# A change to a kernel

A Trainium2 kernel in Tile. Each change is traced through the code before it is run; then its result is given, and at the end why.

## The inputs

From the reference program:

~~~python
D_MODEL = 1024
BATCH = 1
SEQ = 512
DEPTH = 2
HEAD_DIM = 64
ATTN_SCALE = HEAD_DIM ** -0.5
ROPE_THETA = 10000.0
Q_BLOCK = 128
NEG_INF = -1e30
NORM_EPS = 1e-6
A_HEADS = D_MODEL // (4 * HEAD_DIM)
A_KV_HEADS = max(1, A_HEADS // 2)
A_WINDOW = 128
B_HEADS = D_MODEL // (4 * HEAD_DIM)
B_KV_HEADS = 1
CMP_STRIDE = 16
CMP_LEN = 2 * CMP_STRIDE
CMP_HIDDEN = 4 * HEAD_DIM
SLC_LEN = 64
SLC_TOPK = 16
NSA_WINDOW = 512
SLC_FORCED_SCORE = 1e9
C_HEAD_DIM = 128
C_HEADS = D_MODEL // (2 * C_HEAD_DIM)
CONV_WIDTH = 4
GDN_CHUNK = 64
D_FF_RAW = -(-8 * D_MODEL // 3)
D_FF = -(-D_FF_RAW // 256) * 256
A_Q = A_HEADS * HEAD_DIM
A_KV = A_KV_HEADS * HEAD_DIM
B_Q = B_HEADS * HEAD_DIM
B_KV = B_KV_HEADS * HEAD_DIM
B_GATES = 3 * B_HEADS
C_QK = C_HEADS * C_HEAD_DIM
MIX_WIDTH = A_Q + B_Q + C_QK
IN_SPLITS = (A_Q, A_KV, A_KV, B_Q, B_KV, B_KV, B_KV, B_KV, B_KV, B_KV, B_GATES, 3 * C_QK, C_QK, C_HEADS, C_HEADS)
IN_WIDTH = sum(IN_SPLITS)
_drawn_inputs = setup_inputs
def setup_inputs(seed: int = 0) -> dict:
    key = jax.random.key(seed)
    ks = jax.random.split(key, 24)
    f32 = jnp.float32
    L, D = DEPTH, D_MODEL
    cmp_in = CMP_LEN * HEAD_DIM
    def nrm(k, shape, scale):
        return jax.random.normal(k, shape, f32) * scale
    dt = jnp.exp(jax.random.uniform(ks[16], (L, C_HEADS), f32, math.log(1e-3), math.log(1e-1)))
    return {
        'x': nrm(ks[0], (BATCH, SEQ, D), 1.0),
        'c': nrm(ks[1], (BATCH, D), 1.0),
        'norm_mix': 1.0 + nrm(ks[2], (L, D), 0.1),
        'norm_ffn': 1.0 + nrm(ks[3], (L, D), 0.1),
        'ada_w': nrm(ks[4], (L, D, 6 * D), 0.5 * D ** -0.5),
        'ada_b': nrm(ks[5], (L, 6 * D), 0.01),
        'w_in': nrm(ks[6], (L, D, IN_WIDTH), D ** -0.5),
        'attn_sinks': nrm(ks[7], (L, A_HEADS), 1.0),
        'cmp_k_w1': nrm(ks[8], (L, cmp_in, CMP_HIDDEN), cmp_in ** -0.5),
        'cmp_k_w2': nrm(ks[9], (L, CMP_HIDDEN, HEAD_DIM), CMP_HIDDEN ** -0.5),
        'cmp_v_w1': nrm(ks[10], (L, cmp_in, CMP_HIDDEN), cmp_in ** -0.5),
        'cmp_v_w2': nrm(ks[11], (L, CMP_HIDDEN, HEAD_DIM), CMP_HIDDEN ** -0.5),
        'cmp_pe_k': nrm(ks[12], (L, CMP_LEN, HEAD_DIM), 0.1),
        'cmp_pe_v': nrm(ks[13], (L, CMP_LEN, HEAD_DIM), 0.1),
        'gdn_conv_w': nrm(ks[14], (L, CONV_WIDTH, 3 * C_QK), CONV_WIDTH ** -0.5),
        'gdn_A_log': jnp.log(jax.random.uniform(ks[15], (L, C_HEADS), f32, 1.0, 16.0)),
        'gdn_dt_bias': dt + jnp.log(-jnp.expm1(-dt)),
        'gdn_norm': 1.0 + nrm(ks[17], (L, C_HEAD_DIM), 0.1),
        'w_out': nrm(ks[18], (L, MIX_WIDTH, D), MIX_WIDTH ** -0.5),
        'w_gate_up': nrm(ks[19], (L, D, 2 * D_FF), D ** -0.5),
        'w_down': nrm(ks[20], (L, D_FF, D), D_FF ** -0.5),
        'final_norm': 1.0 + nrm(ks[21], (D,), 0.1),
    }
def setup_inputs(seed=0):
    import zlib
    import numpy as np
    out = dict(_drawn_inputs(seed))
    spreads = {}
    factors = {'ada_b': 3.952,
     'attn_sinks': 33.305,
     'cmp_k_w1': 5.295,
     'cmp_k_w2': 5.023,
     'cmp_pe_k': 8.0,
     'cmp_pe_v': 8.0,
     'gdn_A_log': 3.808,
     'gdn_norm': 3.222}
    for name, (base, spread) in spreads.items():
        noise = np.random.default_rng([zlib.crc32(name.encode()), seed]).standard_normal(out[name].shape)
        drawn = base * np.exp(spread * noise) if base else spread * noise
        out[name] = jnp.asarray(drawn.astype(out[name].dtype))
    for name, factor in factors.items():
        out[name] = (out[name] * factor).astype(out[name].dtype)
    return out
~~~

## The kernel

This version passes the check below. Parts that the changes do not touch are left out, as marked.

~~~python
from contextlib import ExitStack
import numpy as np
import concourse.bass as bass
import concourse.tile as tile
from concourse import mybir
F32 = mybir.dt.float32
F32R = mybir.dt.float32r
AF = mybir.ActivationFunctionType
OP = mybir.AluOpType
AX = mybir.AxisListType
PSUM = bass.MemoryType.PSUM
D = 1024
S = 512
DEPTH = 2
NK = 8
NB = 4
NH = 4
HD = 64
CD = 128
D_FF = 2816
NF = D_FF // 128
NCMP = 31
CMPW = 32
EPS = 1e-6
NEG = -1e30
SCALE = HD ** -0.5
AQ, AK, AV, BQ, BKC, BKS, BVS, BKW, BVW, CQKV, CZ, CAB = (
    0, 256, 384, 512, 768, 896, 960, 1024, 1088, 1164, 2700, 3212)
_CONST = {}
def _consts():
# ... lines 31 to 55 left out
    low = (j % 32 >= 16).astype(f)
    parts["half"] = np.concatenate([1 - low, low], axis=1)
    parts["corner"] = low * (np.arange(32)[None, :] < 16).astype(f)
    parts["cos"] = np.concatenate([cos] * 4, axis=0)
    parts["sin"] = np.concatenate([-sin, sin, -sin, sin], axis=0)
    parts["eye16"] = np.broadcast_to(np.eye(16, dtype=f).reshape(1, 256), (128, 256))
    at, cols = {}, 0
    for name, a in parts.items():
        at[name] = (cols, a.shape[1])
        cols += a.shape[1]
    return np.ascontiguousarray(np.concatenate(list(parts.values()), axis=1)), at
CONSTS, CONST_AT = _consts()
def trunk(ctx, tc, I, out, dbg=None):
    nc = tc.nc
    V, A, G, T = nc.vector, nc.scalar, nc.gpsimd, nc.tensor
    dbg = dbg or {}
    cp = ctx.enter_context(tc.tile_pool(name="cp", bufs=1))
    xp = ctx.enter_context(tc.tile_pool(name="xp", bufs=1))
    b8 = ctx.enter_context(tc.tile_pool(name="b8", bufs=1))
    wr = ctx.enter_context(tc.tile_pool(name="wr", bufs=2))
    wp = ctx.enter_context(tc.tile_pool(name="wp", bufs=2))
    c8 = ctx.enter_context(tc.tile_pool(name="c8", bufs=1))
    ab = ctx.enter_context(tc.tile_pool(name="ab", bufs=3))
    s2 = ctx.enter_context(tc.tile_pool(name="s2", bufs=16))
    sm = ctx.enter_context(tc.tile_pool(name="sm", bufs=1))
    ps = ctx.enter_context(tc.tile_pool(name="ps", bufs=3, space=PSUM))
    BANKS = dict(mm=2, gd=2, tp=2, po=2)
    def P(tag, name):
        return ps.tile([128, 512], F32, tag=tag, name=name, bufs=BANKS[tag])
    SLOTS = dict(u=6, g=4, vn=1, st=1, pt=2)
    SLOT_OF = dict(ssq="st", vn="vn", st="st", ptt="pt", ee="pt")
    for n in ("gsq", "dt", "td", "pq", "p64", "osq", "kd"):
        SLOT_OF[n] = "g"
    def S2(name, dt=F32):
        tag = SLOT_OF.get(name, "u")
        return s2.tile([128, 512], dt, tag=tag, name=name, bufs=SLOTS[tag])
    def B8(tag, name, shape=(128, 4, 512), dt=F32):
        n = int(np.prod(shape[1:]))
        t = b8.tile([128, 2048], dt, tag=tag, name=name)
        t = t[:, :n]
        if len(shape) == 3:
            t = t.rearrange("p (a b) -> p a b", a=shape[1])
        return t
    def small(name, n, bufs=2):
        return sm.tile([128, n], F32, tag=name, name=name, bufs=bufs)
    def mm(o, l, r, start=True, stop=True):
        return T.matmul(o, l, r, start=start, stop=stop)
    def view4(t):
        return t.rearrange("p (a b) -> p a b", a=4)
    cst = cp.tile([128, CONST_AT["eye16"][0]], F32, name="cst")
    def const(name):
        a, n = CONST_AT[name]
        return cst[:, a:a + n]
    ident = const("ident")
    nv = 113 + 8
    vrow = [S2(f"vrow{l}") for l in range(DEPTH)]
    vcol = [cp.tile([128, nv], F32, name=f"vcol{l}") for l in range(DEPTH)]
    mods = [cp.tile([128, 48], F32, name=f"mods{l}") for l in range(DEPTH)]
    na = [cp.tile([128, 8], F32, name=f"na{i}") for i in range(2 * DEPTH)]
    hsc = cp.tile([128, DEPTH, 12], F32, name="hsc")
    mhalf = cp.tile([128, 16], F32, name="mhalf")
    onesd = cp.tile([128, 2], F32, name="onesd")
    scol = cp.tile([128, 8], F32, name="scol")
    cst_ = [cp.tile([128, 128], F32, name=f"cs{j}") for j in range(2)]
    xws = [cp.tile([128, 2, 4, 32], F32, name=f"xw{j}") for j in range(2)]
    kc = cp.tile([128, 64], F32, name="kc")
    vcb = cp.tile([128, 2, 128], F32, name="vcb")
    for t in cst_ + xws + [kc, vcb]:
        G.memset(t, 0.0)
    def rows(ap, n):
        return ap.rearrange("(r c) -> r c", c=128)[:n]
    nc.sync.dma_start(cst[:, 0:128], I["consts"][:, 0:128])
    nc.sync.dma_start(vrow[0][113:121, :128], rows(I["c"][0], 8))
    def load_vrows(l):
        v = vrow[l]
        nc.sync.dma_start(v[0:8, :128], rows(I["norm_mix"][l], 8))
        nc.sync.dma_start(v[8:16, :128], rows(I["norm_ffn"][l], 8))
        nc.sync.dma_start(v[16:64, :128], rows(I["ada_b"][l], 48))
        nc.sync.dma_start(v[64:112, :128], I["gdn_conv_w"][l].rearrange("w (r c) -> (w r) c", c=128))
        nc.sync.dma_start(v[112:113, :128], rows(I["gdn_norm"][l], 1))
    load_vrows(0)
    xin = [B8(f"q{2 + j}", f"xin{j}", (128, 2, 1024)) for j in range(2)]
    for j in range(2):
        nc.sync.dma_start(xin[j], I["x"][0, 256 * j:256 * j + 256].rearrange("(b p) c -> p b c", p=128))
    V.memset(mhalf, -0.5)
    V.memset(onesd, 1.0 / D)
    def turn_vrows(l, n):
        p = P("tp", "pv")
        T.transpose(p[:, :n], vrow[l][0:n, :128], ident[0:n, 0:n])
        V.tensor_copy(vcol[l][:, :n], p[:, :n])
    turn_vrows(0, 121)
    A.activation(scol, vcol[0][:, 113:121], AF.Silu)
    def ada_raw():
        return wr.tile([128, 4, 512], F32, tag="wraw", name="araw")
    def ada_raw3():
        ada_raw3.n = 1 - getattr(ada_raw3, "n", 1)
        return B8(f"q{ada_raw3.n}", "araw3")
    def ada_raw2():
        return ab.tile([128, 2, 512], F32, tag="ab", name="araw2")
    def ada(l, m, halves=(0, 1), tile_=ada_raw, eng=G):
        for half in halves:
            c0 = m * D + half * 512
            c = m * 8 + half * 4
            k = 0
            acc = None
            while k < NK:
                raw = tile_()
                nk = raw.shape[1]
                nc.sync.dma_start(raw, I["ada_w"][l, k * 128:(k + nk) * 128, c0:c0 + 512]
                                  .rearrange("(k p) c -> p k c", p=128))
                for kk in range(nk):
                    t = raw[:, kk]
                    if tile_ is ada_raw:
                        if k == 0:
                            acc = S2("acc")
                        o = acc
                    else:
                        o = t
                    if eng is V and k:
                        V.scalar_tensor_tensor(o, t, scol[:, k:k + 1], acc, op0=OP.mult, op1=OP.add)
                    elif eng is V:
                        V.tensor_scalar(o, t, scol[:, 0:1], None, op0=OP.mult)
                    elif k:
                        A.activation(t, t, AF.Copy, scale=scol[:, k:k + 1])
                        G.tensor_tensor(o, t, acc, op=OP.add)
                    else:
                        A.activation(o, t, AF.Copy, scale=scol[:, 0:1])
                    acc = o
                    k += 1
                yield
            p = P("tp", "pada")
            for j in range(4):
                T.transpose(p[:, j * 128:j * 128 + 128], acc[:, j * 128:j * 128 + 128], ident)
            V.tensor_reduce(mods[l][:, c:c + 4], view4(p), axis=AX.X, op=OP.add)
            V.tensor_add(mods[l][:, c:c + 4], mods[l][:, c:c + 4], vcol[l][:, 16 + c:20 + c])
            if m in (1, 4):
                i = 2 * l + (m == 4)
                g = (0 if m == 1 else 8) + half * 4
                V.scalar_tensor_tensor(na[i][:, half * 4:half * 4 + 4], mods[l][:, c:c + 4], 1.0, vcol[l][:, g:g + 4],
                                       op0=OP.add, op1=OP.mult)
    def run(g):
        for _ in g:
            pass
    HALF = (slice(0, 256), slice(256, 512))
    class Norm:
        def __init__(self, a, b, tags):
            self.a, self.b, self.tags = a, b, tags
            self.pre, self.ssq = None, S2("ssq")
        def add(self, k, sl=slice(0, 512), eng=V):
            if k == 0:
                A.activation(self.ssq[:, sl], xt[k][:, sl], AF.Square)
                return
            sq = S2("sq")
            A.activation(sq[:, sl], xt[k][:, sl], AF.Square)
            eng.tensor_tensor(self.ssq[:, sl], self.ssq[:, sl], sq[:, sl], op=OP.add)
        def stat(self, i):
            p = P("tp", "pstat")
            for b in range(2):
                mm(p[:, b:b + 1], self.ssq[:, i * 256 + b * 128:i * 256 + b * 128 + 128], onesd[:, 0:1])
            ms = small("ms", 2)
            V.tensor_scalar(ms, p[:, 0:2], EPS, None, op0=OP.add)
            rs = small("rs", 2)
            G.tensor_tensor(rs, ms, mhalf[:, 0:2], op=OP.pow)
            pb = P("po", "pbc")[:, 0:256]
            for b in range(2):
                mm(pb[:, b * 128:b * 128 + 128], rs[:, b:b + 1].to_broadcast([128, 128]), ident)
            return pb
        def finish(self, i):
            if i == 0:
                self.h = [B8(t, n, dt=F32R) for t, n in zip(self.tags, ("hh0", "hl0", "hh1", "hl1"))]
            sl, pb = HALF[i], self.pre[i] if self.pre else self.stat(i)
            for k in range(NK):
                yield
                hi, lo = (t[:, k % 4, sl] for t in self.h[2 * (k // 4):2 * (k // 4) + 2])
                t = S2("ht")[:, 0:256]
                bk = self.b[:, k:k + 1]
                V.scalar_tensor_tensor(t, xt[k][:, sl], self.a[:, k:k + 1], pb, op0=OP.mult, op1=OP.mult)
                if k % 2:
                    A.activation(t, t, AF.Identity, bias=bk)
                    A.activation(hi, t, AF.Copy)
                    G.tensor_tensor(lo, t, hi.bitcast(F32), op=OP.subtract)
                    continue
                A.activation(hi, t, AF.Identity, bias=bk)
                V.scalar_tensor_tensor(lo, t, bk, hi.bitcast(F32), op0=OP.add, op1=OP.subtract)
        def parts(self):
            return tuple([self.h[2 * (k // 4) + n][:, k % 4] for k in range(NK)] for n in (0, 1))
    MIX, FFN = ("h0", "h1", "q2", "q3"), ("h0", "h1", "h2", "h3")
    class Last:
        def add(self, k, sl, eng):
            pass
    def norm_mix(l):
        return Norm(na[2 * l], mods[l][:, 0:8], MIX)
    def norm_ffn(l):
        return Norm(na[2 * l + 1], mods[l][:, 24:32], FFN)
    xt = [xp.tile([128, 512], F32, name=f"x{k}") for k in range(NK)]
    for k in range(NK):
# ... lines 252 to 254 left out
        A.activation(xt[k], p, AF.Copy)
    first = iter([(b8, t) for t in ("h0", "h1", "q0", "q1")] + [(c8, t) for t in ("ck", "cq", "cv", "cz")])
    def first_raw():
        pool, tag = next(first)
        return pool.tile([128, 4, 512], F32, tag=tag, name="araw")
    def vt_weights(l):
        wt = [[], []]
        tl = [(B8("h2", "wth", (128, 7, 276), F32R), B8("h3", "wtl", (128, 7, 276), F32R)),
              (S2("wth7", F32R)[:, :276].unsqueeze(1), S2("wtl7", F32R)[:, :276].unsqueeze(1))]
        for k0, nk in ((0, 3), (3, 3), (6, 2)):
            raw = ab.tile([128, 1024], F32, tag="ab", name="rawt")[:, :nk * 276].rearrange("p (k c) -> p k c", k=nk)
            for c0, n, o in ((AV, 128, 0), (BVS, 64, 128), (BVW, 76, 192), (CAB, 8, 268)):
                nc.sync.dma_start(raw[:, :, o:o + n], I["w_in"][l, 128 * k0:128 * (k0 + nk), c0:c0 + n]
                                  .rearrange("(k p) c -> p k c", p=128))
            for i, q in ((0, slice(k0, min(k0 + nk, 7))), (1, slice(0, 1)))[:1 + (k0 == 6)]:
                hi, lo = (t[:, q] for t in tl[i])
                n = hi.shape[1]
                src = raw[:, i:i + n]
                A.activation(hi, src, AF.Copy)
                G.tensor_tensor(lo, src, hi.bitcast(F32), op=OP.subtract)
                for k in range(n):
                    wt[0].append(hi[:, k])
                    wt[1].append(lo[:, k])
        return wt
    norm = norm_mix(0)
    for k in range(NK):
        norm.add(k)
    norm.pre = [norm.stat(i) for i in range(2)]
    for half, m in ((0, 1), (0, 0), (1, 0), (1, 1)):
        if (half, m) == (1, 1):
            vt = vt_weights(0)
        run(ada(0, m, (half,), first_raw, G if (half, m) == (0, 0) else V))
    for i in range(2):
        run(norm.finish(i))
    def raw_piece(w, r0, nk, c0, n):
        raw = wr.tile([128, 2048], F32, tag="wraw", name="wraw")
        v = raw[:, :nk * n].rearrange("p (k c) -> p k c", k=nk)
        nc.sync.dma_start(v, w[r0:r0 + 128 * nk, c0:c0 + n].rearrange("(k p) c -> p k c", p=128))
        return v
    def split(src, to=None):
        nk, n = src.shape[1], src.shape[2]
        if to is not None:
            hi, lo = to
        else:
            hi, lo = (wp.tile([128, 1024], F32R, tag=t, name=t)[:, :nk * n].rearrange("p (k c) -> p k c", k=nk)
                      for t in ("whi", "wlo"))
        A.activation(hi, src, AF.Copy)
        V.tensor_tensor(lo, src, hi.bitcast(F32), op=OP.subtract)
        return hi, lo
    def product(p, w, r, c0=0, sl=slice(0, 512)):
        (wh, wl), (rh, rl) = w, r
        n = len(rh)
        for k in range(n):
            a, b = wh[:, k, c0:c0 + 128], wl[:, k, c0:c0 + 128]
            mm(p[:, sl], a, rh[k][:, sl], start=(k == 0), stop=False)
            mm(p[:, sl], a, rl[k][:, sl], start=False, stop=False)
            mm(p[:, sl], b, rh[k][:, sl], start=False, stop=(k == n - 1))
    def update(m, p, g, norm_, sl=slice(0, 512)):
        V.scalar_tensor_tensor(xt[m][:, sl], p[:, sl], g, xt[m][:, sl], op0=OP.mult, op1=OP.add)
        if norm_ is not None:
            norm_.add(m, sl, G if m < NK - 1 else V)
    def late():
        nc.sync.dma_start(cst[:, 128:], I["consts"][:, 128:CONST_AT["eye16"][0]])
        for l in range(DEPTH):
            for n, name in enumerate(("attn_sinks", "gdn_A_log", "gdn_dt_bias")):
                src = I[name]
                nc.sync.dma_start(hsc[:, l, 4 * n:4 * n + 4], bass.AP(
                    tensor=src.tensor, offset=src.offset + 4 * l, ap=[[0, 128], [1, 4]]))
        load_vrows(1)
        turn_vrows(1, 113)
    def halves(ms, tile_, then, n):
        for m in ms:
            tile_(0, m)
        after = then(0)
        for j, m in enumerate(ms):
            tile_(1, m)
            for _ in range(n if j else 1):
                next(after, None)
        run(after)
        run(then(1))
    def resident(i, k, n):
        t = c8.tile([128, 2, k, n], F32R, tag=("ck", "cq", "cv", "cz")[i], name="wres")
        return t[:, 0], t[:, 1]
    def layer(l, side, norm, vt):
        w_in = I["w_in"][l]
        vc, md = vcol[l], mods[l]
        def feed(n=2):
            for _ in range(n):
                next(side, None)
        h = norm.parts()
        wt = vt if vt is not None else vt_weights(l)
        ck_raw = raw_piece(w_in, 0, NK, CQKV + 512, 256)
        if l == 0:
            late()
        vtok = c8.tile([128, NB, 256], F32, tag="vtok", name="vtok")
# ... lines 350 to 369 left out
        V.tensor_scalar(z, e, 2.0, None, op0=OP.add)
# ... lines 371 to 378 left out
        V.scalar_tensor_tensor(q, q, 1.0, z, op0=OP.add, op1=OP.mult)
        V.tensor_scalar(xa, xa, 0.0, None, op0=OP.max)
        V.scalar_tensor_tensor(xa, q, 2.0, xa, op0=OP.mult, op1=OP.add)
# ... lines 382 to 387 left out
        for n, name in enumerate(("inc", "suf", "one", "anc")):
            mm(p[:, 16 * n:16 * n + 16], const(name).to_broadcast([128, 128]) if name == "one" else const(name), gg)
        eg = small("eg", 48, 1)
        A.activation(eg, p[:, 0:48], AF.Exp)
# ... lines 392 to 394 left out
        ckv = {n: c8.tile([128, NH, S], F32, tag=n, name=n) for n in ("ck", "cq", "cv", "cz")}
        def conv(p, n, hd):
            ti = {"cq": 0, "ck": 4, "cv": 8}[n] + hd
            cw = [vc[:, 64 + 12 * w + ti:65 + 12 * w + ti] for w in range(4)]
            acc = S2("cacc")
            A.activation(acc, p, AF.Identity, scale=cw[3])
            for s in (1, 2, 3):
                V.scalar_tensor_tensor(acc[:, s:], p[:, :S - s], cw[3 - s], acc[:, s:], op0=OP.mult, op1=OP.add)
            if n != "cv":
                A.activation(ckv[n][:, hd], acc, AF.Silu)
                return
            A.activation(acc, acc, AF.Silu)
            p = P("gd", "pt")
            for c in range(NB):
                T.transpose(p[:, c * 128:c * 128 + 128], acc[:, c * 128:c * 128 + 128], ident)
            V.tensor_tensor(ckv[n][:, :, hd * 128:hd * 128 + 128], view4(p),
                            beta[:, :, hd:hd + 1].to_broadcast([128, 4, 128]), op=OP.mult)
        def pair_(c0, then, first=None):
            raw = raw_piece(w_in, 0, NK, c0, 256) if first is None else first
            for j in range(2):
                w = split(raw[:, :, j * 128:j * 128 + 128])
                p = P("mm" if first is None else "gd", "pj")
                for sl in (slice(0, 512),) if first is None else HALF:
                    product(p, w, h, 0, sl)
                then(p, j)
                feed()
                yield
        def pair(*args):
            run(pair_(*args))
        def convs(n, off):
            for j in range(2):
                pair(CQKV + off + 256 * j, lambda p, i: conv(p, n, 2 * j + i), ck_raw if (n, j) == ("ck", 0) else None)
        convs("ck", 512)
        convs("cq", 0)
        ck, cq, cv, cz = ckv["ck"], ckv["cq"], ckv["cv"], ckv["cz"]
        ss = small("ss", 32, 1)
        def turn(src, c):
            p = P("gd", "pt")
            for hd in range(NH):
                T.transpose(p[:, hd * 128:hd * 128 + 128], src[:, hd, c * 128:c * 128 + 128], ident)
            return p
        def sumsq(p, dst, junk):
            A.activation(junk if len(p.shape) == 2 else view4(junk), p, AF.Square)
            V.tensor_reduce(dst, view4(junk), axis=AX.X, op=OP.add)
        for c in range(NB):
# ... lines 440 to 446 left out
        V.tensor_scalar(ss, ss, EPS, None, op0=OP.add)
# ... lines 448 to 458 left out
        V.tensor_mul(qsc, rqs, egc)
        at = B8("q1", "at", (128, 16, 128))
        qk = B8("h2", "qk", (128, 16, 128))
        for c in range(NB):
            cs = slice(c * 128, c * 128 + 128)
# ... lines 464 to 474 left out
            for hd in range(NH):
                i = 4 * c + hd
                mm(p[:, hd * 128:hd * 128 + 128], bneg[:, i:i + 1].to_broadcast([128, 128]), ident)
            ee = S2("ee")
            V.tensor_tensor(ee, p, dt_, op=OP.mult)
            G.tensor_tensor(view4(dt_), view4(dt_), ident.unsqueeze(1).to_broadcast([128, 4, 128]), op=OP.add)
            for src, dst, f in ((ck, at, ee), (cq, qk, dt_)):
                p = P("gd", "pkk")
                for hd in range(NH):
# ... lines 484 to 488 left out
        convs("cv", 1024)
        lane = B8("q0", "lane", (128, 2048))
        al = lane[:, 0:512].rearrange("p (i j) -> p i j", i=16)
        a16 = lane[:, 512:768].rearrange("p (i j) -> p i j", i=16)
        xl = lane[:, 768:1024].rearrange("p (i c) -> p i c", i=16)
        pr = lane[:, 1024:1280].rearrange("p (i c) -> p i c", i=16)
        x2 = lane[:, 1280:1792].rearrange("p (x i c) -> p x i c", x=2, i=16)
        up = B8("h3", "up", (128, 16, 128))
        G.memset(up, 0.0)
        for r in range(4):
            s = slice(32 * r, 32 * r + 32)
            V.transpose(al[s].rearrange("p i (h m) -> p i h m", h=2), at[s, :, s].rearrange("p m (h i) -> p i h m", h=2))
        nc.sync.dma_start(lane[:, 768:1024], I["consts"][:, CONST_AT["eye16"][0]:])
        m0, m1 = (const("half")[:, n:n + 1] for n in range(2))
        V.tensor_scalar(a16, al[:, :, 0:16], m0, None, op0=OP.mult)
        V.scalar_tensor_tensor(a16, al[:, :, 16:32], m1, a16, op0=OP.mult, op1=OP.add)
# ... lines 505 to 529 left out
        V.tensor_tensor(td, p16, d16, op=OP.add)
# ... lines 531 to 562 left out
        for j in range(2):
# ... lines 564 to 566 left out
            V.tensor_copy(up[0:64, 8 * j:8 * j + 8, 64:128], p[0:64])
        och, ocl = B8("q0", "och", dt=F32R), B8("q1", "ocl", dt=F32R)
        st = None
        for c in range(NB):
            cs = slice(c * 128, c * 128 + 128)
# ... lines 572 to 578 left out
            if c:
                p = P("gd", "pks")
                for hd in range(NH):
                    mm(p[:, hs[hd]], ck[:, hd, cs], st[:, hs[hd]])
                for hd in range(NH):
                    i = 4 * c + hd
# ... lines 585 to 587 left out
            for hd in range(NH):
                mm(p[:, hs[hd]], up[:, 4 * c + hd], r_[:, hs[hd]])
            vn = S2("vn")
            A.activation(vn, p, AF.Copy)
            ot = cq[:, :, cs]
            if c:
                p = P("gd", "pqs")
                for hd in range(NH):
                    mm(p[:, hs[hd]], cq[:, hd, cs], st[:, hs[hd]])
                for hd in range(NH):
                    i = 4 * c + hd
                    A.activation(ot[:, hd], p[:, hs[hd]], AF.Identity, scale=qsc[:, i:i + 1])
            if c < NB - 1:
                p = P("gd", "psu")
                for hd in range(NH):
                    mm(p[:, hs[hd]], kd[:, hs[hd]], vn[:, hs[hd]])
                if c == 0:
                    st = S2("st")
                    V.tensor_copy(st, p)
                else:
                    for hd in range(NH):
                        i = 4 * c + hd
                        V.scalar_tensor_tensor(st[:, hs[hd]], st[:, hs[hd]], eglast[:, i:i + 1], p[:, hs[hd]],
                                               op0=OP.mult, op1=OP.add)
            p = P("gd", "pin")
            for hd in range(NH):
                mm(p[:, hs[hd]], qk[:, 4 * c + hd], vn[:, hs[hd]])
            for hd in range(NH):
                i = 4 * c + hd
                if c:
                    V.scalar_tensor_tensor(ot[:, hd], p[:, hs[hd]], rqs[:, i:i + 1], ot[:, hd],
                                           op0=OP.mult, op1=OP.add)
                else:
                    A.activation(ot[:, hd], p[:, hs[hd]], AF.Identity, scale=rqs[:, i:i + 1])
        def rope(p, dst):
            w = S2("sw")
            for r in range(4):
                A.activation(w[32 * r:32 * r + 32], p[32 * (r ^ 1):32 * (r ^ 1) + 32], AF.Copy)
            V.tensor_tensor(dst, p, const("cos"), op=OP.mult)
            G.tensor_tensor(w, w, const("sin"), op=OP.mult)
            V.tensor_add(dst, dst, w)
        def stack_q(src, half, dst):
            a, b = (slice(0, 64), slice(64, 128)) if half == 0 else (slice(64, 128), slice(0, 64))
            A.activation(dst[a], src[a], AF.Copy)
            V.tensor_tensor(dst[b], src[a], dst[a].bitcast(F32), op=OP.subtract)
        def stack_k(src, half, hi, lo):
            a = slice(64 * half, 64 * half + 64)
            for b in (slice(0, 64), slice(64, 128)):
                A.activation(hi[b], src[a], AF.Copy)
            for b in (slice(0, 64), slice(64, 128)):
                V.tensor_tensor(lo[b], src[a], hi[a].bitcast(F32), op=OP.subtract)
        aq, bq, bqr = (ab.tile([128, 2, 512], F32, tag="ab", name=n) for n in ("aq", "bq", "bqr"))
        kvx = c8.tile([128, 2, 512], F32, tag="kvx", name="kvx")
        ksw = c8.tile([128, 512], F32, tag="ksw", name="ksw")
        akd = ab.tile([128, 2, 512], F32, tag="ab4", name="akd", bufs=1)
        def single(view, then):
            w = split(view)
            p = P("mm", "pj")
            product(p, w, h)
            then(p)
        def shifted(p):
            for j in range(2):
                src = p[64 * j:64 * j + 64]
                A.activation(kvx[0:64, j], src, AF.Copy)
                A.activation(kvx[64:128, j, 0:S - 1], src[:, 1:S], AF.Copy)
        def both(p, j):
            A.activation(bq[:, j], p, AF.Copy)
            rope(p, bqr[:, j])
        def rope_k(p):
            t = S2("kr")
            rope(p, t)
            for j in range(2):
                for b in range(2):
                    A.activation(akd[64 * b:64 * b + 64, j], t[64 * j:64 * j + 64], AF.Copy)
# ... lines 662 to 668 left out
        w2 = c8.tile([128, 2, 3, 64], F32, tag="w2", name="w2")
# ... lines 670 to 672 left out
        def squeeze(piece):
            raw = wr.tile([128, 2, 4, 256], F32, tag="wraw", name="craw")
# ... lines 675 to 677 left out
            for j in range(2):
                win = bass.AP(tensor=kvx.tensor, offset=kvx.offset + 512 * j + 8 * piece,
                              ap=[kvx.ap[0], [2, 4], [16, NCMP]])
                V.tensor_tensor(xw[:, j, :, 0:NCMP], win,
                                pet[:, 16 * j + 4 * piece:16 * j + 4 * piece + 4].unsqueeze(2).to_broadcast([128, 4, NCMP]),
                                op=OP.add)
                for i in range(4):
                    T.matmul(pc[32 * i:32 * i + 32, 256 * j:256 * j + 256], xw[:, j, i], raw[:, j, i],
                             start=(piece == 0 and j == 0), stop=(piece == 3 and j == 1), tile_position=(0, 32 * i))
        raw = raw_piece(w_in, 0, NK, BKC, 256)
        single(raw[:, :, 0:128], shifted)
        raw2 = wr.tile([128, 2048], F32, tag="wraw", name="wraw")[:, :1024].rearrange("p (k c) -> p k c", k=8)
# ... lines 690 to 695 left out
        def rope_q(p, j):
            rope(p, aq[:, j])
            squeeze(2 + j)
# ... lines 699 to 720 left out
        def weights_t(pts, nkb):
            p, t = P("tp", "ppt"), S2("ptt")
            res = []
            for pt in pts:
                o = len(res) * nkb
                for kb in range(nkb):
                    T.transpose(p[:, (o + kb) * 128:(o + kb) * 128 + 128], pt[:, kb * 128:kb * 128 + 128], ident)
                res.append(t[:, o * 128:(o + nkb) * 128])
            n = len(pts) * nkb * 128
            A.activation(t[:, :n], p[:, :n], AF.Copy)
            return res
        def attend(score, order, qb, k0, mask, wgt, sink=None):
            n = (qb + 1 - k0) * 128
            mx, lsum = small("mx", 4, 4), small("lsum", 4, 4)
            pts = [None] * NH
            pack = 512 // n
            for i, hd in enumerate(order):
                if i % pack == 0:
                    pb, tb = P("mm", "psc"), S2("sc")
                p, t = (x[:, i % pack * n:i % pack * n + n] for x in (pb, tb))
                score(p, hd, slice(qb * 128, qb * 128 + 128), slice(k0 * 128, k0 * 128 + n))
                V.tensor_tensor_reduce(t, p, mask[:, mask.shape[1] - n:], 1.0, -3e38, OP.add, OP.max, mx[:, hd:hd + 1])
                pts[hd] = t
            nm = small("nm", 4, 4)
            if sink is not None:
                V.scalar_tensor_tensor(mx, sink, 1.0 / SCALE, mx, op0=OP.mult, op1=OP.max)
            V.tensor_scalar(nm, mx, -SCALE, None, op0=OP.mult)
            for hd in range(NH):
                A.activation(pts[hd], pts[hd], AF.Exp, bias=nm[:, hd:hd + 1], scale=SCALE,
                             accum_out=lsum[:, hd:hd + 1])
            if sink is not None:
                es = small("es", 4, 4)
                V.tensor_add(es, sink, nm)
                A.activation(es, es, AF.Exp)
                V.tensor_add(lsum, lsum, es)
            V.reciprocal(lsum, lsum)
            if wgt is not None:
                V.tensor_mul(lsum, lsum, wgt)
            for hd in range(NH):
                (V, G)[hd % 2].tensor_scalar(pts[hd], pts[hd], lsum[:, hd:hd + 1], None, op0=OP.mult)
            return pts
        def emit_o(po, qb):
            v = po[:, 0:256].rearrange("p (a b) -> p a b", a=2)
            o = (slice(None), slice(2, 4), slice(qb * 128, qb * 128 + 128))
            A.activation(abh[o], v, AF.Copy)
            V.tensor_tensor(abl[o], v, abh[o].bitcast(F32), op=OP.subtract)
        def mix_values(po, pts, nkb, val, start, stop):
            for j2 in range(2):
                two = pts[2 * j2:2 * j2 + 2]
                pt = weights_t(two, nkb) if nkb <= 2 else weights_t(two[:1], nkb) + weights_t(two[1:], nkb)
                for j in range(nkb):
                    for i in range(2):
                        mm(po[64 * i:64 * i + 64, 128 * j2:128 * j2 + 128], val(j, 2 * j2 + i),
                           pt[i][:, j * 128:j * 128 + 128],
                           start=(start and j2 == 0 and j == 0), stop=(stop and j2 == 1 and j == nkb - 1))
        sink = hsc[:, l, 0:4]
        def score_a(p, hd, qs, ks):
            b = slice(64 * (hd % 2), 64 * (hd % 2) + 64)
            mm(p, aq[b, hd // 2, qs], akd[b, hd // 2, ks])
        def cz_pairs():
            for j in range(2):
                yield from pair_(CZ + 256 * j, lambda p, i: A.activation(cz[:, 2 * j + i], p, AF.Silu))
        cz_tiles = cz_pairs()
        for qb in range(NB):
            k0 = max(qb - 1, 0)
            pts = attend(score_a, (0, 2, 1, 3), qb, k0, const("mband"), None, sink)
            po = P("po", "poa")
            mix_values(po, pts, qb + 1 - k0, lambda j, hd: vtok[:, k0 + j, 64 * (hd // 2):64 * (hd // 2) + 64], True, True)
            A.activation(aq[:, :, qb * 128:qb * 128 + 128], po[:, 0:256].rearrange("p (a b) -> p a b", a=2), AF.Copy)
            for _ in range((1, 2, 1, 0)[qb]):
                next(cz_tiles, None)
        def gdn_out(c):
            cs = slice(c * 128, c * 128 + 128)
            ot = cq[:, :, cs]
            j = S2("osq")
            so = small("so", 4)
            sumsq(ot, so, j)
            V.tensor_scalar(so, so, 1.0 / CD, EPS, op0=OP.mult, op1=OP.add)
            ro = small("ro", 4)
            G.tensor_tensor(ro, so, mhalf[:, 0:4], op=OP.pow)
            G.tensor_tensor(ot, ot, ro.unsqueeze(2).to_broadcast([128, 4, 128]), op=OP.mult)
            p = P("gd", "pot")
            for hd in range(NH):
                T.transpose(p[:, hd * 128:hd * 128 + 128], ot[:, hd], ident)
            V.scalar_tensor_tensor(view4(j), view4(p), vc[:, 112:113], cz[:, :, cs], op0=OP.mult, op1=OP.mult)
            A.activation(och[:, :, cs], view4(j), AF.Copy)
            V.tensor_tensor(ocl[:, :, cs], view4(j), och[:, :, cs].bitcast(F32), op=OP.subtract)
        for c in range(NB):
            gdn_out(c)
        bqs, bks, abh, abl = (B8(t, n, dt=F32R) for t, n in zip(MIX, ("bqs", "bks", "abh", "abl")))
        A.activation(abh[:, 0:2], aq, AF.Copy)
        V.tensor_tensor(abl[:, 0:2], aq, abh[:, 0:2].bitcast(F32), op=OP.subtract)
# ... lines 813 to 827 left out
            mx, lsum = small("mx", 4, 4), small("lsum", 4, 4)
            V.tensor_reduce(mx, t4, axis=AX.X, op=OP.max)
            nm = small("nm", 4, 4)
            V.tensor_scalar(nm, mx, -SCALE, None, op0=OP.mult)
            for hd in range(NH):
                A.activation(t4[:, hd], t4[:, hd], AF.Exp, bias=nm[:, hd:hd + 1], scale=SCALE)
            V.tensor_tensor(t4, t4, cvd[:, qb].unsqueeze(1).to_broadcast([128, 4, NCMP]), op=OP.mult)
            V.tensor_reduce(lsum, t4, axis=AX.X, op=OP.add)
            V.tensor_scalar(lsum, lsum, 1e-30, None, op0=OP.max)
            V.reciprocal(lsum, lsum)
            V.tensor_mul(lsum, lsum, sg[:, qb, 0:4])
            V.tensor_tensor(t4, t4, lsum.unsqueeze(2).to_broadcast([128, 4, NCMP]), op=OP.mult)
            ptc, = weights_t([t], 1)
            po = P("po", "pob")
            for j in range(2):
                mm(po[:, 128 * j:128 * j + 128], vcb[:, j], ptc[:, 0:128], start=(j == 0), stop=False)
            for br in range(2):
                def score_b(p, hd, qs, ks):
                    mm(p, bqs[:, hd, qs], bks[:, 2 * br, ks], stop=False)
                    mm(p, bqs[:, hd, qs], bks[:, 2 * br + 1, ks], start=False)
                pts = attend(score_b, (0, 1, 2, 3), qb, 0, const("mfull"), sg[:, qb, 4 + 4 * br:8 + 4 * br])
                mix_values(po, pts, qb + 1, lambda j, hd: vtok[:, j, 128 + 64 * br:192 + 64 * br], False, br == 1)
            emit_o(po, qb)
        oh = [abh[:, j] for j in range(4)] + [och[:, j] for j in range(4)]
        ol = [abl[:, j] for j in range(4)] + [ocl[:, j] for j in range(4)]
        norm = norm_ffn(l)
        for piece in range(2):
            raw = raw_piece(I["w_out"][l], 0, NK, 256 * piece, 256)
            for j in range(2):
                m = 2 * piece + j
                p = P(("mm", "gd")[j], "pw")
                product(p, split(raw[:, :, j * 128:j * 128 + 128]), (oh, ol))
                update(m, p, md[:, 16 + m:17 + m], norm)
        w = []
        for piece in range(2, 4):
            raw = raw_piece(I["w_out"][l], 0, NK, 256 * piece, 256)
            for j in range(2):
                w.append(split(raw[:, :, j * 128:j * 128 + 128], resident(len(w), 8, 128)))
        def last_tiles(i, m):
            p = P(("mm", "gd")[m % 2], "pw")
            product(p, w[m - 4], (oh, ol), 0, HALF[i])
            update(m, p, md[:, 16 + m:17 + m], norm, HALF[i])
        halves(range(4, NK), last_tiles, norm.finish, 3)
        return norm
    def ffn(l, side, norm, following, then):
        md = mods[l]
        h = norm.parts()
        wg, wd = I["w_gate_up"][l], I["w_down"][l]
        def spare(n):
            return [ab.tile([128, 8, 128], F32R, tag="ab4" if n and q else "ab", bufs=1 if n and q else 3, name="wsp")
                    for q in range(2)]
        for g in range(6):
            f0, nt = max(4 * g - 2, 0), 4 if g else 2
            hh, hl = (B8(f"q{(g + 1) % 2 * 2 + j}", n, dt=F32R) for j, n in ((0, "fh"), (1, "fl")))
            for t0 in range(0, nt, 2):
                rg = raw_piece(wg, 0, NK, (f0 + t0) * 128, 256)
                ru = raw_piece(wg, 0, NK, D_FF + (f0 + t0) * 128, 256)
                for jobs in ((0, 1),) if f0 + t0 == 0 else ((0,), (1,)):
                    ws = {}
                    for j in jobs:
                        to = j and len(jobs) == 2
                        ws[j] = [split(q[:, :, j * 128:j * 128 + 128], spare(n) if to else None)
                                 for n, q in enumerate((rg, ru))]
                    for sl in HALF if len(jobs) == 2 else (slice(0, 512),):
                        for j in jobs:
                            t = t0 + j
                            pg, pu = P("mm", "pg"), P("gd", "pu")
                            product(pg, ws[j][0], h, 0, sl)
                            product(pu, ws[j][1], h, 0, sl)
                            s = S2("sil")[:, sl]
                            A.activation(s, pg[:, sl], AF.Silu)
                            V.tensor_tensor(s, s, pu[:, sl], op=OP.mult)
                            A.activation(hh[:, t, sl], s, AF.Copy)
                            V.tensor_tensor(hl[:, t, sl], s, hh[:, t, sl].bitcast(F32), op=OP.subtract)
                    for _ in range(2):
                        next(side, None)
                    if l == 0 and len(jobs) == 2:
                        run(ada(0, 5, tile_=ada_raw3))
            r = ([hh[:, t] for t in range(nt)], [hl[:, t] for t in range(nt)])
            if f0 + nt < NF:
                for c0 in range(0, D, 512):
                    raw = raw_piece(wd, f0 * 128, nt, c0, 512)
                    for c1 in range(0, 512, 256):
                        w = split(raw[:, :, c1:c1 + 256])
                        for c2 in (0, 128):
                            m = (c0 + c1 + c2) // 128
                            p = P("tp" if c2 else "po", "pd")
                            product(p, w, r, c2)
                            update(m, p, md[:, 40 + m:41 + m], None)
                    next(side, None)
                continue
            run(side)
            norm = following()
            w = []
            for c0 in range(0, D, 512):
                raw = raw_piece(wd, f0 * 128, nt, c0, 512)
                for c1 in range(0, 512, 256):
                    w.append(split(raw[:, :, c1:c1 + 256], resident(len(w), 4, 256)))
            def last_tiles(i, m):
                p = P(("po", "tp", "mm", "gd")[m % 4], "pd")
                product(p, w[m // 2], r, m % 2 * 128, HALF[i])
                update(m, p, md[:, 40 + m:41 + m], norm, HALF[i])
            halves(range(NK), last_tiles, lambda i: then(norm, i), 2)
        return norm
    def chain(*gens):
        for g in gens:
            yield from g
    def last(norm, i):
        if i == 0:
            fn = norm.fn = ab.tile([128, 1024], F32, tag="ab", name="fn")
            src = I["final_norm"]
            nc.sync.dma_start(fn, bass.AP(tensor=src.tensor, offset=src.offset, ap=[[0, 128], [1, 1024]]))
        fn = norm.fn
        for b in range(2 * i, 2 * i + 2):
            yield
            p2 = [P("mm", "pf"), P("gd", "pf")]
            for k in range(NK):
                T.transpose(p2[k // 4][:, 128 * (k % 4):128 * (k % 4) + 128], xt[k][:, b * 128:b * 128 + 128], ident)
            s = small("fs", 2)
            j = S2("fsq")
            for n in range(2):
                A.activation(j, p2[n], AF.Square, accum_out=s[:, n:n + 1])
            r = small("fr", 1)
            V.tensor_add(r, s[:, 0:1], s[:, 1:2])
            V.tensor_scalar(r, r, 1.0 / D, EPS, op0=OP.mult, op1=OP.add)
            G.tensor_tensor(r, r, mhalf[:, 0:1], op=OP.pow)
            o = ab.tile([128, 1024], F32, tag="ab", name="of")
            for n in range(2):
                V.scalar_tensor_tensor(o[:, 512 * n:512 * n + 512], p2[n], r[:, 0:1], fn[:, 512 * n:512 * n + 512],
                                       op0=OP.mult, op1=OP.mult)
            nc.sync.dma_start(out[0, b * 128:b * 128 + 128], o)
    for l in range(DEPTH):
        side = chain(*[ada(0, m, tile_=ada_raw2) for m in ((2, 4, 3) if l == 0 else ())])
        norm = layer(l, side, norm, None if l else vt)
        run(side)
        if l < DEPTH - 1:
            side = chain(*[ada(n, m, tile_=ada_raw2) for n, m in ((1, 1), (1, 0), (1, 2), (1, 3), (1, 4), (1, 5))])
            norm = ffn(l, side, norm, lambda: norm_mix(l + 1), Norm.finish)
            run(side)
        else:
            ffn(l, iter(()), norm, Last, last)
_INS = ["x", "c", "norm_mix", "norm_ffn", "ada_w", "ada_b", "w_in", "attn_sinks", "cmp_k_w1", "cmp_k_w2", "cmp_v_w1",
        "cmp_v_w2", "cmp_pe_k", "cmp_pe_v", "gdn_conv_w", "gdn_A_log", "gdn_dt_bias", "gdn_norm", "w_out",
        "w_gate_up", "w_down", "final_norm"]
def kernel(**inputs):
    import concourse.bacc as bacc
    from concourse.bass_utils import run_bass_kernel_spmd
    nc = bacc.Bacc("TRN2", target_bir_lowering=False, num_devices=1, dynamic_dma_scratch_size=1024)
    arrays, aps = {}, {}
    for name in _INS:
        a = np.ascontiguousarray(inputs[name])
        arrays[f"in_{name}_dram"] = a
        aps[name] = nc.dram_tensor(f"in_{name}_dram", a.shape, mybir.dt.from_np(a.dtype), kind="ExternalInput").ap()
    arrays["consts_dram"] = CONSTS
    aps["consts"] = nc.dram_tensor("consts_dram", CONSTS.shape, F32, kind="ExternalInput").ap()
    out = nc.dram_tensor("out_0_dram", (1, S, D), F32, kind="ExternalOutput").ap()
    with tile.TileContext(nc, schedule_with_timeline_sim=True) as tc, ExitStack() as ctx:
        trunk(ctx, tc, aps, out)
    r = run_bass_kernel_spmd(nc, [arrays], core_ids=[0])
    return r.results[0]["out_0_dram"]
~~~

## The check

Each version is built for the chip and then run in the instruction-level simulator with its race detector on. The run must end, and the outputs must be finite and agree with the reference within bounds. A version can fail by a data race, a semaphore race, a deadlock, NaN or inf, wrong values, a read of memory that it has not written, or a refusal by the build. The simulator fills memory that was never written with NaN and refuses most reads of bytes that still belong to an earlier tile. Tile gives a tile its slot at its first write; tiles of one tag take their slots in the order in which the code first writes them, while other ready work may be reordered; a deadlock over slots is found when the kernel is built. The race detector takes semaphore waits and drains, with what follows from them, as order. Queue order serves between TensorE's matmuls and transposes, except in the row-tile case below; on another engine it does not order a compute instruction's write after an earlier compute instruction's read, whatever the distance. It also counts as data races, when nothing orders them, two engines on one PSUM bank and 32-partition quadrant, reads included; two matmuls from different row tiles of one tiling mode into one bank and quadrant; and two Pool instructions in which different Q7 cores both read or both write the same 16 partitions, the cores being counted from each operand's start partition. A wait on an engine's compute instruction covers its earlier compute instructions. Most reads of SBUF or PSUM bytes last written under another tensor's name are refused, padding included.

## Change 1, to the kernel above

~~~diff
--- before.py
+++ after.py
@@ -82,8 +82,8 @@
     BANKS = dict(mm=2, gd=2, tp=2, po=2)
     def P(tag, name):
         return ps.tile([128, 512], F32, tag=tag, name=name, bufs=BANKS[tag])
-    SLOTS = dict(u=6, g=4, vn=1, st=1, pt=2)
-    SLOT_OF = dict(ssq="st", vn="vn", st="st", ptt="pt", ee="pt")
+    SLOTS = dict(u=6, g=4, acc=1, vn=1, st=1, pt=2)
+    SLOT_OF = dict(acc="acc", ssq="st", vn="vn", st="st", ptt="pt", ee="pt")
     for n in ("gsq", "dt", "td", "pq", "p64", "osq", "kd"):
         SLOT_OF[n] = "g"
     def S2(name, dt=F32):
@@ -145,14 +145,11 @@
         V.tensor_copy(vcol[l][:, :n], p[:, :n])
     turn_vrows(0, 121)
     A.activation(scol, vcol[0][:, 113:121], AF.Silu)
-    def ada_raw():
-        return wr.tile([128, 4, 512], F32, tag="wraw", name="araw")
     def ada_raw3():
-        ada_raw3.n = 1 - getattr(ada_raw3, "n", 1)
-        return B8(f"q{ada_raw3.n}", "araw3")
+        return c8.tile([128, 2, 512], F32, tag="kvx", name="araw3")
     def ada_raw2():
         return ab.tile([128, 2, 512], F32, tag="ab", name="araw2")
-    def ada(l, m, halves=(0, 1), tile_=ada_raw, eng=G):
+    def ada(l, m, tile_, halves=(0, 1), eng=G):
         for half in halves:
             c0 = m * D + half * 512
             c = m * 8 + half * 4
@@ -165,7 +162,7 @@
                                   .rearrange("(k p) c -> p k c", p=128))
                 for kk in range(nk):
                     t = raw[:, kk]
-                    if tile_ is ada_raw:
+                    if tile_ is ada_raw3:
                         if k == 0:
                             acc = S2("acc")
                         o = acc
@@ -283,7 +280,7 @@
     for half, m in ((0, 1), (0, 0), (1, 0), (1, 1)):
         if (half, m) == (1, 1):
             vt = vt_weights(0)
-        run(ada(0, m, (half,), first_raw, G if (half, m) == (0, 0) else V))
+        run(ada(0, m, first_raw, (half,), G if (half, m) == (0, 0) else V))
     for i in range(2):
         run(norm.finish(i))
     def raw_piece(w, r0, nk, c0, n):
@@ -781,6 +778,7 @@
             for j in range(2):
                 yield from pair_(CZ + 256 * j, lambda p, i: A.activation(cz[:, 2 * j + i], p, AF.Silu))
         cz_tiles = cz_pairs()
+        more = ada(0, 5, ada_raw3) if l == 0 else iter(())
         for qb in range(NB):
             k0 = max(qb - 1, 0)
             pts = attend(score_a, (0, 2, 1, 3), qb, k0, const("mband"), None, sink)
@@ -848,6 +846,9 @@
                 pts = attend(score_b, (0, 1, 2, 3), qb, 0, const("mfull"), sg[:, qb, 4 + 4 * br:8 + 4 * br])
                 mix_values(po, pts, qb + 1, lambda j, hd: vtok[:, j, 128 + 64 * br:192 + 64 * br], False, br == 1)
             emit_o(po, qb)
+            next(more, None)
+            next(more, None)
+        run(more)
         oh = [abh[:, j] for j in range(4)] + [och[:, j] for j in range(4)]
         ol = [abl[:, j] for j in range(4)] + [ocl[:, j] for j in range(4)]
         norm = norm_ffn(l)
@@ -901,8 +902,6 @@
                             V.tensor_tensor(hl[:, t, sl], s, hh[:, t, sl].bitcast(F32), op=OP.subtract)
                     for _ in range(2):
                         next(side, None)
-                    if l == 0 and len(jobs) == 2:
-                        run(ada(0, 5, tile_=ada_raw3))
             r = ([hh[:, t] for t in range(nt)], [hl[:, t] for t in range(nt)])
             if f0 + nt < NF:
                 for c0 in range(0, D, 512):
@@ -957,11 +956,11 @@
                                        op0=OP.mult, op1=OP.mult)
             nc.sync.dma_start(out[0, b * 128:b * 128 + 128], o)
     for l in range(DEPTH):
-        side = chain(*[ada(0, m, tile_=ada_raw2) for m in ((2, 4, 3) if l == 0 else ())])
+        side = chain(*[ada(0, m, ada_raw2) for m in ((2, 4, 3) if l == 0 else ())])
         norm = layer(l, side, norm, None if l else vt)
         run(side)
         if l < DEPTH - 1:
-            side = chain(*[ada(n, m, tile_=ada_raw2) for n, m in ((1, 1), (1, 0), (1, 2), (1, 3), (1, 4), (1, 5))])
+            side = chain(*[ada(n, m, ada_raw2) for n, m in ((1, 1), (1, 0), (1, 2), (1, 3), (1, 4), (1, 5))])
             norm = ffn(l, side, norm, lambda: norm_mix(l + 1), Norm.finish)
             run(side)
         else:
~~~

### Trace

1. The hunks in order.
   - `SLOTS` and `SLOT_OF` gain tag `acc` with one slot of [128,512] F32, 2048 bytes per partition, in pool `s2`.
   - `ada_raw` goes. `ada_raw3` becomes a [128,2,512] F32 tile of `c8`, tag `kvx`. `ada` takes `tile_` as its third positional argument.
   - The test that selects `S2("acc")` is now `tile_ is ada_raw3`.
   - The `first_raw` call is reordered to `(0, m, first_raw, (half,), eng)`.
   - `layer` creates `more = ada(0, 5, ada_raw3) if l == 0 else iter(())`.
   - The second attention loop advances `more` twice per block, then `run(more)`.
   - `ffn` loses `run(ada(0, 5, tile_=ada_raw3))`.
   - The two `side` chains pass `ada_raw2` by position.

2. Arguments. With `def ada(l, m, tile_, halves=(0, 1), eng=G)`, the prologue binds `tile_=first_raw`, `halves=(half,)` and `eng` G or V, as before. The side calls bind `tile_=ada_raw2` and leave `eng=G`, also as before. The moved call binds both halves and G. No printed call uses the removed `ada_raw`. All calls bind correctly.

3. Trips of the moved generator. `nk = raw.shape[1]` is 2, so one half takes k = 0, 2, 4, 6: four tiles and four yields. Both halves give eight yields.
   - qb=0: nexts 1 and 2 process k 0..3 of half 0.
   - qb=1: nexts 3 and 4 process k 4..7.
   - qb=2: next 5 resumes after the fourth yield, emits the four transposes, the reduce and the add into `mods[0][:, 40:44]`, then starts half 1 with k 0,1. Next 6 takes k 2,3.
   - qb=3: nexts 7 and 8 take k 4..7.
   - `run(more)` then emits the closing transposes and writes `mods[0][:, 44:48]`.
   Every column of m=5 is written.

4. Data of one half. At k=0, `acc = S2("acc")`, `o = acc`, and `A.activation(o, t, AF.Copy, scale=scol[:, 0:1])` writes all 512 columns. At k=1, `A.activation(t, t, AF.Copy, scale=scol[:, k:k + 1])` scales in place, then `G.tensor_tensor(o, t, acc, op=OP.add)` adds into `acc`. Could a later tile take a new `acc`? `if k == 0` is true once per half, so k=2..7 keep the same tile. The sum has the same terms in the same order as the old chain through `o = t`. The values are unchanged.

5. Legality on the engines. `G.tensor_tensor` reads `kvx` and `acc` bytes, both SBUF, and writes SBUF, all from partition 0 over 128 partitions. Each Q7 core stays on its own 16 partitions, so consecutive Pool adds give no cross-core overlap. Its output equals one input exactly, element for element. The dependence of one add on the previous, and of the Pool add on the ScalarE write, are tile accesses for which Tile emits the waits. ScalarE in place on `t` is the form already used for `ab` tiles. The transposes read `acc` from SBUF into a `tp` bank, as before.

6. Tag `acc`, one slot. Does the second half's tile wait on something later in the code? It is first written by the k=0 activation of half 1. It needs the four transposes of half 0, and those are emitted earlier in the same next (number 5). No other name maps to `acc`. No cycle arises.

7. Tag `kvx`, one slot. The earlier tenant is `kvx = c8.tile([128, 2, 512], F32, tag="kvx", name="kvx")`. Its printed readers are the `win` patterns inside `squeeze`, with squeezes 2 and 3 issued from `rope_q`, before the attention helpers. The DMA of the first `araw3` is in the loop after `gdn_out`. Its slot wait is therefore on VectorE reads that come earlier and do not depend on it. Size: 2*512*4 = 4096 bytes in both, so the tag does not grow.
   Successive `araw3` tiles: tile k=2,3 needs the ScalarE and Pool accesses of tile k=0,1, all emitted before the yield. Layer 1 later makes a new `kvx`; its first write waits for the last Pool add of half 1, emitted in next 8 of layer 0. Both orders are forward.
   Lines 662 to 720 and 813 to 827 are partly left out; whether one of them places another tile under `kvx` cannot be read. The printed lines show none.

8. Is stale data read through `kvx` in layer 1? `A.activation(kvx[64:128, j, 0:S - 1], ...)` leaves column 511 of the upper half unwritten. The largest `win` index is 8*3 + 2*3 + 16*30 = 510. Column 511 is not read, so the bytes of `araw3` under it do not matter.

9. The sync queue. Could a DMA for `araw3` sit in front of one that its own slot needs? The k=0 DMA waits on reads from `squeeze`, whose `craw` loads are earlier in the code. Later `araw3` DMAs wait on scaling and adds that need `scol`, `acc` and an `araw3` already loaded. The loads of `w_out` come after `run(more)` in the code and gate nothing in `ada`. The queue is only delayed.

10. PSUM. `p = P("tp", "pada")` shares `tp` (2 banks) with `weights_t`. Each next happens after `emit_o(po, qb)`, with all `ppt` tiles of that block already copied out by `A.activation(t[:, :n], p[:, :n], AF.Copy)`. `pada` is read by one VectorE reduce and is then free. No live tile shares its bank. No accumulation group is open across it, and `po` has its own tag.

11. The `u` ring. At qb=3 `attend` uses n=512 and pack=1, so four `sc` tiles live out of six. `acc` has its own slot and would otherwise have stayed live across blocks in `u`. With the new tag, the ring of `u` sees no added tile.

12. Removal from `ffn`. The old call used `q0` and `q1` inside g=0, after its gate/up products and before g=1. At g=0 `hh`,`hl` take q2,q3; at g=1 they take q0,q1, whose previous tenants are now `och`,`ocl`, last read by `last_tiles` in `layer`. That read precedes them in code, so the slots come free. The consumer `md[:, 40 + m:41 + m]` in `ffn` reads columns 40..47, written now in `layer`. For l=1 these columns come from the side chain `(1, 5)`, untouched. `vcol[0][:, 56:64]` is filled by `turn_vrows(0, 121)`. No read lost its writer.

13. Space. Growth is 2048 bytes. Visible: b8 65536, wr 16384, wp 16384, xp 16384, ab 12288+4096, s2 30720, c8 at least 32768+4096+4096+2048+1536. That is 206336 bytes, or 201.5 KiB. `cp` without `cst` adds 6032 bytes before padding. The width of `cst` sits in `_consts`, partly left out. Printed uses suggest about 2340 columns or more (four 512-wide or 256-wide tables plus several of 128), roughly 9.5 to 11 KiB. `sm` and the hidden `c8` tiles add perhaps 2 to 3 KiB. The estimate is about 219 to 222 KiB. Active memory is 224 KiB by the Trainium skill's SBUF page, which takes off 16 KiB for the descriptor scratch; here `dynamic_dma_scratch_size=1024` suggests a smaller carveout. The total cannot be formed, and the margin is thin: this stays open as a risk of refusal, not a finding.

14. Weighing. No race, stale read, slot cycle or changed value follows from the printed lines. The riskiest new access is the `araw3` DMA into the slot of `kvx`, closed by the squeezes being issued through `rope_q` before the loop. The only real residue is the 2 KiB of growth in a nearly full SBUF, with a hidden sharer of `kvx` well behind. The forecast is that the version builds and passes.

Verdict before the run: it passes the check (chance of passing: 77 in 100).

### Result

The version passed the check.

## Why change 1 passed

A near version deadlocked:

~~~text
DeadlockException: Deadlock detected!
Tile araw3_2882 (needed by I-2883, InstDMACopy from kernel.py::163) is waiting for a slot of tag 'kvx' of pool 'c8' (bufs=1); all of that tag's slots are held by araw3_2877.
Tile whi_3491 (needed by I-3493, InstActivation from kernel.py::300) is waiting for a slot of tag 'whi' (without tag= or offset=, a tile's tag is its name) of pool 'wp' (bufs=2); all of that tag's slots are held by whi_3425, whi_3456.
Tile wraw_3904 (needed by I-3905, InstDMACopy from kernel.py::291) is waiting for a slot of tag 'wraw' (without tag= or offset=, a tile's tag is its name) of pool 'wr' (bufs=2); all of that tag's slots are held by wraw_3488, wraw_3902.
[cut]
~~~

From that version to this one (the hunks that bear on the fault; 4 others are left out):

~~~diff
--- before.py
+++ after.py
@@ -83,6 +83,6 @@
     def P(tag, name):
         return ps.tile([128, 512], F32, tag=tag, name=name, bufs=BANKS[tag])
-    SLOTS = dict(u=6, g=4, vn=1, st=1, pt=2)
-    SLOT_OF = dict(ssq="st", vn="vn", st="st", ptt="pt", ee="pt")
+    SLOTS = dict(u=6, g=4, acc=1, vn=1, st=1, pt=2)
+    SLOT_OF = dict(acc="acc", ssq="st", vn="vn", st="st", ptt="pt", ee="pt")
     for n in ("gsq", "dt", "td", "pq", "p64", "osq", "kd"):
         SLOT_OF[n] = "g"
@@ -165,5 +163,5 @@
                 for kk in range(nk):
                     t = raw[:, kk]
-                    if tile_ is ada_raw:
+                    if tile_ is ada_raw3:
                         if k == 0:
                             acc = S2("acc")
~~~

The place most easily broken is the handover between successive `araw3` tiles in the one slot of tag `kvx`. Each tile holds only two k. What saves it is `if tile_ is ada_raw3:` with `acc = S2("acc")` and `o = acc`. The running sum lives in pool `s2`, so the last access to the tile of k=0,1 is the Pool add of k=1. That add needs nothing from the next tile. The slot comes free, and the DMA of k=2,3 can start.

The near version also took its `araw3` tiles from the one slot of `kvx` in `c8`, as the message shows, but tested `tile_ is ada_raw` and had no `acc` slot; its other differences are not printed. With `ada_raw3` passed, `o = t` left the sum inside the raw tile. The add at k=2, `G.tensor_tensor(o, t, acc, op=OP.add)`, reads the old tile through `acc` and the new one through `t`. The new one cannot be loaded until the old one is released. The message names this pair directly: araw3_2882 waits for `kvx` (bufs=1), held by araw3_2877. The `whi` and `wraw` waits are likely consequences.

The rule comes from the message and the stated slot behaviour: a tile keeps its slot until its last access. `acc=1` in `SLOTS` gives the sum a slot apart from the `u` ring; its second tile needs only the transposes of half 0, which are earlier in the code. Leaving the sum in `u` is not run.

On a chip. No chip run of this version is shown, and a pass in the simulator leaves that open.

The trace in hindsight. The forecast was right. Steps 4 and 7 decided it: the sum stays in one `acc` tile, and the accesses of tile k=0,1 are "all emitted before the yield". Step 14 credits "the squeezes being issued through `rope_q` before the loop"; those also stood in the near version, which deadlocked, so they do not close the risk between `araw3` tiles. The 206336 and 6032 bytes of step 13 recount correctly, the second before padding. Its width of `cst`, and its "2 to 3 KiB" for `sm` and hidden tiles, were guesses about left-out lines; 2340 columns are 9360 bytes, or 9.1 KiB, so its lower figure of 9.5 KiB does not match its own column count. The result settles that everything fits, and that no left-out tenant of `kvx` breaks this version.

To carry over. When a load loop moves to a tag with one slot, check whether a value carried between trips lives inside the loaded tile; if the next trip reads it together with the new tile, the slot can never pass on.
